# A change to a kernel

A Trainium2 kernel in raw Bass. Each change is traced through the code before it is run; then its result is given, and at the end why.

## The inputs

From the reference program:

~~~python
D_MODEL = 1024
BATCH = 1
SEQ = 512
DEPTH = 2
HEAD_DIM = 64
N_HEADS_A = 6
DILATED_PATTERNS = ((128, 1), (512, 4), (2048, 16))
N_HEADS_B = 6
Q_LORA_RANK = 384
KV_LORA_RANK = 256
QK_NOPE_DIM = 64
QK_ROPE_DIM = 32
V_HEAD_DIM = 64
ROPE_BASE = 10000.0
MLA_Q_BLOCK = 128
N_HEADS_C = 4
GRID_W = 64
NA_ROWS = 8
NA_COLS = 16
NA_COL_BLOCK = 16
NA_COL_SPAN = 32
WIDTH_A = N_HEADS_A * HEAD_DIM
WIDTH_B = N_HEADS_B * V_HEAD_DIM
WIDTH_C = N_HEADS_C * HEAD_DIM
MIX_WIDTH = WIDTH_A + WIDTH_B + WIDTH_C
SPLIT_SIZES = (WIDTH_A, WIDTH_A, WIDTH_A, Q_LORA_RANK, KV_LORA_RANK, QK_ROPE_DIM, WIDTH_C, WIDTH_C, WIDTH_C)
IN_COLS = sum(SPLIT_SIZES)
D_FF = 2816
N_EXPERTS = 8
TOP_K = 2
D_FF_EXPERT = 3584
MOE_BLOCK = 128
RMS_EPS = 1e-6
NEG_INF = -1e30
kernel_name = "hybrid_dilated_mla_neighbourhood_moe_encoder"
_drawn_inputs = setup_inputs
def setup_inputs(seed: int = 0) -> dict:
    key = jax.random.key(seed)
    ks = jax.random.split(key, 24)
    f32 = jnp.float32
    n_dense = (DEPTH + 1) // 2
    n_moe = DEPTH // 2
    res = (2 * DEPTH) ** -0.5
    def normal(k, shape, fan_in, gain=1.0):
        return jax.random.normal(k, shape, f32) * (gain * fan_in ** -0.5)
    def norm_gain(k, shape):
        return 1.0 + 0.02 * jax.random.normal(k, shape, f32)
    return {
        "x": jax.random.normal(ks[0], (BATCH, SEQ, D_MODEL), f32),
        "g_mix": norm_gain(ks[1], (DEPTH, D_MODEL)),
        "w_in": normal(ks[2], (DEPTH, D_MODEL, IN_COLS), D_MODEL),
        "g_q": norm_gain(ks[3], (DEPTH, Q_LORA_RANK)),
        "g_kv": norm_gain(ks[4], (DEPTH, KV_LORA_RANK)),
        "w_uq": normal(ks[5], (DEPTH, Q_LORA_RANK, N_HEADS_B * (QK_NOPE_DIM + QK_ROPE_DIM)), Q_LORA_RANK),
        "w_ukv": normal(ks[6], (DEPTH, KV_LORA_RANK, N_HEADS_B * (QK_NOPE_DIM + V_HEAD_DIM)), KV_LORA_RANK),
        "rpb": 0.1 * jax.random.normal(ks[7], (DEPTH, N_HEADS_C, 2 * NA_ROWS - 1, 2 * NA_COLS - 1), f32),
        "g_out_a": norm_gain(ks[8], (DEPTH, WIDTH_A)),
        "g_out_b": norm_gain(ks[9], (DEPTH, WIDTH_B)),
        "g_out_c": norm_gain(ks[10], (DEPTH, WIDTH_C)),
        "w_o": normal(ks[11], (DEPTH, MIX_WIDTH, D_MODEL), MIX_WIDTH, res),
        "g_ffn": norm_gain(ks[12], (DEPTH, D_MODEL)),
        "w1": normal(ks[13], (n_dense, D_MODEL, D_FF), D_MODEL),
        "w3": normal(ks[14], (n_dense, D_MODEL, D_FF), D_MODEL),
        "w2": normal(ks[15], (n_dense, D_FF, D_MODEL), D_FF, res),
        "w_router": normal(ks[16], (n_moe, D_MODEL, N_EXPERTS), D_MODEL),
        "e_w1": normal(ks[17], (n_moe, N_EXPERTS, D_MODEL, D_FF_EXPERT), D_MODEL),
        "e_w3": normal(ks[18], (n_moe, N_EXPERTS, D_MODEL, D_FF_EXPERT), D_MODEL),
        "e_w2": normal(ks[19], (n_moe, N_EXPERTS, D_FF_EXPERT, D_MODEL), D_FF_EXPERT, res),
        "g_final": norm_gain(ks[20], (D_MODEL,)),
    }
def setup_inputs(seed=0):
    import zlib
    import numpy as np
    out = dict(_drawn_inputs(seed))
    spreads = {}
    factors = {'g_q': 5.59,
     'g_kv': 3.313,
     'g_out_a': 4.992,
     'g_out_b': 4.04,
     'g_out_c': 5.026,
     'g_ffn': 3.173,
     'g_final': 2.965}
    for name, (base, spread) in spreads.items():
        noise = np.random.default_rng([zlib.crc32(name.encode()), seed]).standard_normal(out[name].shape)
        drawn = base * np.exp(spread * noise) if base else spread * noise
        out[name] = __import__('jax').numpy.asarray(drawn.astype(out[name].dtype))
    for name, factor in factors.items():
        out[name] = (out[name] * factor).astype(out[name].dtype)
    return out
~~~

## The kernel

This version passes the check below. Parts that the changes do not touch are left out, as marked.

~~~python
from contextlib import ExitStack
import concourse.bass as bass
from concourse import mybir
F32 = mybir.dt.float32
F32R = mybir.dt.float32r
U32 = mybir.dt.uint32
I32 = mybir.dt.int32
ALU = mybir.AluOpType
ACT = mybir.ActivationFunctionType
AX = mybir.AxisListType
P = 128
SEQ, D, LAYERS = 512, 1024, 2
NT = SEQ // P
ND = D // P
HD = 64
HA, HB, HC = 6, 6, 4
NH = HA + HB + HC
RQ, RKV, ROPE = 384, 256, 32
QKB = HD + ROPE
WA, WB, WC = HA * HD, HB * HD, HC * HD
IN_COLS = 3 * WA + RQ + RKV + ROPE + 3 * WC
COL_QA, COL_KA, COL_VA = 0, WA, 2 * WA
COL_B = 3 * WA
COL_QC = COL_B + RQ + RKV + ROPE
COL_KC, COL_VC = COL_QC + WC, COL_QC + 2 * WC
DB = RQ + RKV + ROPE
DFF = 2816
NE, DFE = 8, 3584
GRID, NAR, NAC = 64, 8, 16
EPS = 1e-6
NEG = -1e30
STRIP = 2 * SEQ - P
UNIT = 2 * P
NU = (2 * SEQ) // UNIT + NE - 1
PADW = 128
RING = 6144
T_ID = 0
T_EPS = T_ID + P
T_COS = T_EPS + 1
T_SIN = T_COS + NT * HB * 16
T_DIST = T_SIN + NT * HB * 16
T_AMASK = T_DIST + STRIP
T_CMASK = T_AMASK + STRIP
T_TRI = T_CMASK + GRID
T_ONES = T_TRI + P
T_UNIT = T_ONES + P
T_E = T_UNIT + NU * NE
T_W = T_E + NE
PAIRS = [("A", 0), ("A", 1), ("A", 2), ("B", 0), ("B", 1), ("B", 2), ("C", 0), ("C", 1)]
STEPS = NH * NT
FT = DFF // P
FE = DFE // P
ARENA = 25472
ROWS = 2 * D
FC = 4
CHUNKS = FE // FC
SLOTS = 7
SLOT = ND * FC * P
PARTS = 3 * CHUNKS
EHS = 4
GIVEN_GU, GIVEN_FREE, GIVEN_Y, GIVEN_TURN = FE, 4, 4, 2
Y_TURNS = {2: (0, 1), 4: (2, 3)}
CLASSES = [128, 132, 136, 140, 144, 148, 152, 156, 160, 168, 176, 184, 192, 208, 224, 256]
HIGH = -(1 << 12)
WS = 3
VS = 3
GROUPS = [(0, WA), (WA, WA + WB), (WA + WB, D)]
CH = DFF // UNIT
SLOPES = [2.0 ** (-8.0 * (h + 1) / HA) for h in range(HA)]
QSCALE = {"A": HD ** -0.5, "B": QKB ** -0.5, "C": HD ** -0.5}
ROT = 6
def front_jobs():
    j = []
    for t in range(NT + 1):
        j += [(("hT", t, i), "AD"[i]) for i in range(2)] if t < NT else []
        j += [(("cb", t - 1, i), "AD"[i]) for i in range(2)] if t else []
    j += [(("v", t, i), "AD"[i]) for t in range(NT) for i in range(2)]
    j += [(("cT", t, i), "AD"[i]) for t in range(NT) for i in range(2)]
    j += [(("qn", t, i), "A") for t in range(NT) for i in range(2)]
    j += [(("kvn", t, i), "D") for t in range(NT) for i in range(2)]
    j += prep_jobs(0)
    j += [(("S", 0), "D"), (("S", 1), "D")]
    for g in range(STEPS):
        if g + 2 < STEPS:
            j.append((("S", g + 2), "X" if PAIRS[(g + 2) // 8][0] == "B" else "D"))
        j.append((("PT", g), "AD"[g % 2]))
        p, k = g // 8, g % 8
        if p + 1 < len(PAIRS):
            j += prep_at(p + 1, k)
    for t in range(NT + 1):
        j += [(("yT", t, i), "AD"[i]) for i in range(2)] if t < NT else []
        j += [(("op", t - 1, 0), "D")] if t else []
    return j
def second_norm_jobs(l):
    j = []
    for t in range(NT + 2):
        j += [(("op", t, 1), "D")] if t < NT else []
        j += [(("h2", t - 1, i), "AD"[i]) for i in range(2)] if 1 <= t <= NT else []
        j += [(("lg", t - 2), "D")] if t >= 2 and l == LAYERS - 1 else []
    return j
def prep_jobs(p):
    if PAIRS[p][0] == "B":
        return [(("qk", p, w, i), "D") for i in range(2) for w in range(2)]
    return [(("qk", p, w), "D") for w in range(2)]
def prep_at(p, k):
    js = prep_jobs(p)
    at = [1, 2, 3, 4] if len(js) == 4 else [1, 3]
    return [js[at.index(k)]] if k in at else []
def dense_jobs():
    j = [((m, f), "AD"[m == "u"]) for f in range(FT) for m in ("g", "u")]
    j += [(("d", i, t), "D") for i in range(2) for t in range(NT)]
    return j
def moe_front_jobs():
    return [(("lt",), "D"), (("rk",), "D")]
def split_order():
    order = [("w", 0), ("w", 1), ("x", 0), ("w", 2), ("x", 1), ("x", 2), ("x", 3)]
    order += [("w", j) for j in range(WS, 2 * FT)] + [("h", 0), ("v", 0), ("v", 1)]
    for f in range(1, FT):
        order += [("h", f), ("v", f + 1)]
    return order + [("v", n) for n in range(FT + 1, 2 * FT)]
SPLITS = split_order()
def split_of(kind, j):
    return SPLITS.index((kind, j))
class Jobs:
    def __init__(self):
        self.at, self.who, self.nth, self.count = {}, [], [], {"A": 0, "D": 0, "X": 0}
        self.exps = 0
        for l in range(LAYERS):
            for name, who in front_jobs() + second_norm_jobs(l) + (dense_jobs() if l == 0 else moe_front_jobs()):
                self.at[(l,) + name] = len(self.who)
                self.who.append(who)
                if who == "X":
                    self.nth.append(l * STEPS + name[1] + 1)
                else:
                    self.count[who] += 1
                    self.nth.append(self.count[who])
        self.n = len(self.who)
    def bank(self, *name):
        return self.at[name] % ROT
    def filled(self, *name):
        return self.at[name] + 1
    def emptied(self, *name):
        return self.nth[self.at[name]]
def trunk(nc, a):
    J = Jobs()
    ctx = ExitStack()
    with ctx:
        def sb(name, cols, dt=F32, rows=P):
            return ctx.enter_context(nc.sbuf_tensor(name, [rows, cols], dt))
        def sem(name):
            return ctx.enter_context(nc.semaphore(name))
        ps = ctx.enter_context(nc.psum_tensor("ps", [P, 8, 512], F32))
# ... lines 153 to 156 left out
        ring = sb("weight_ring", 2 * RING)
# ... lines 158 to 163 left out
        def part(n):
            s = off[0]
            off[0] += n
            assert off[0] <= ARENA, off[0]
            return A0[:, s:s + n]
        lat = part(NT * DB + 5 * SEQ)
        qk = part(2 * 2 * 2 * SEQ)
# ... lines 171 to 185 left out
        ql4 = q_low[:, :].rearrange("p (b h s) -> p b h s", b=2, h=2)
        qkh = qk_high[:, :].rearrange("p (b w h s) -> p b w h s", b=2, w=2, h=2)
        kl4 = k_low[:, :].rearrange("p (b h s) -> p b h s", b=2, h=2)
        cn = lat[:, 0:NT * DB].rearrange("p (t c) -> p t c", t=NT)
        cT = lat[:, NT * DB:].rearrange("p (k s) -> p k s", k=5)
        on = lat[:, 0:NT * D].rearrange("p (t d) -> p t d", t=NT)
# ... lines 192 to 220 left out
        at = (FT + 22) * SEQ
        high = A0[:, at:at + 2 * D].rearrange("p (b k c) -> p b k c", b=2, k=ND)
# ... lines 223 to 236 left out
        at = 4 * D + (SLOTS - 3) * SLOT
# ... lines 238 to 247 left out
        XT = hT[:, 0:ND * UNIT].rearrange("p (k s) -> p k s", k=ND)
        back = A0[:, 0:8 * D].rearrange("p (n d) -> p n d", n=2 * NT)
        used = [0]
        def rt(*shape):
            n = 1
            for d in shape:
                n *= d
            v = gains[:, 2 * D + used[0]:2 * D + used[0] + n]
            used[0] += n
            return v.rearrange("p (a b) -> p a b", a=shape[0]) if len(shape) == 2 else v
# ... lines 258 to 270 left out
        rows_dram = nc.dram_tensor("rows_by_slot", [(NU + 2) * UNIT, D], F32).ap()
        y_dram = nc.dram_tensor("results_by_slot", [(NU + 1) * UNIT, D], F32).ap()
        pad_dram = nc.dram_tensor("padded_bias", [GRID, LAYERS * HC * 15, PADW], F32).ap()
# ... lines 274 to 278 left out
        rpb_in, pad_set, pad_out = sem("position_bias_loaded"), sem("pad_set"), sem("pad_stored")
        filled = sem("banks_filled")
        heads_high = sem("high_parts_of_heads_made")
        emptied = {"A": sem("banks_emptied_by_act"), "D": sem("banks_emptied_by_dve"), "X": sem("exponentials_done")}
        sq_done, rms_ready = sem("square_sums_done"), sem("rms_ready")
        h_ready = sem("normed_rows_ready")
        lat_ready = sem("latents_normed")
        rope_ready = sem("rope_done")
# ... lines 287 to 307 left out
        entries = []
        def wsrc(ap, c0, n):
            return ap[:, c0:c0 + n].rearrange("(k p) c -> p k c", p=P)
        def entry(key, loads, last):
            entries.append((key, loads, last))
        for l in range(LAYERS):
# ... lines 314 to 316 left out
                  (l, "v", NT - 1, 1))
            entry((l, "uq"), [(0, 3, HB * QKB, wsrc(w_uq, 0, HB * QKB)),
                              (3 * HB * QKB, 2, HB * P, wsrc(w_ukv, 0, HB * P))], (l, "kvn", NT - 1, 1))
            entry((l, "qkA"), [(0, 8, 2 * WA, wsrc(w_in, COL_QA, 2 * WA))], (l, "qk", 2, 1))
            entry((l, "qkC"), [(0, 8, 2 * WC, wsrc(w_in, COL_QC, 2 * WC))], (l, "qk", 7, 1))
            for i in range(2):
                entry((l, "o", i), [(0, 8, 512, wsrc(w_o, 512 * i, 512))], (l, "op", NT - 1, i))
            if l == 0:
# ... lines 325 to 337 left out
        for n, e in enumerate(entries):
            loads_to[n % 2] += 16 * len(e[1])
            full_at.append(loads_to[n % 2])
        def wview(key, i=0):
            n = n_of[key]
            o, k, c, _ = entries[n][1][i]
            s = (n % 2) * RING + o
            return ring[:, s:s + k * c].rearrange("p (k c) -> p k c", k=k)
        def layer_gains(l):
            return [(g_mix, a["g_mix"][l]), (g_ffn, a["g_ffn"][l]),
                    (g_out[:, 0:WA], a["g_out_a"][l]), (g_out[:, WA:WA + WB], a["g_out_b"][l]),
                    (g_out[:, WA + WB:], a["g_out_c"][l]), (g_q, a["g_q"][l]), (g_kv, a["g_kv"][l])]
        NG = 7
        block = ctx.enter_context(nc.Block())
        def parts_free(engine, kind, j):
            if kind == "w" and j >= WS:
                engine.wait_ge(filled, J.filled(0, "gu"[(j - WS) % 2], (j - WS) // 2))
            elif kind == "v" and j < VS:
                engine.wait_ge(filled, J.filled(0, "u", FT - 2 if j < 2 else FT - 1))
            elif kind == "v" and j - VS == FT - 1:
                engine.wait_ge(filled, J.filled(0, "d", 0, NT - 1))
            elif kind == "v":
                engine.wait_ge(w2_used, j - VS + 1 - (j - VS >= FT))
        @block.sync
        def _(sp):
# ... lines 363 to 381 left out
            L = LAYERS - 1
            def load_part(e, p):
                c, m = divmod(p, 3)
                if m < 2:
                    src = a[("e_w1", "e_w3")[m]][0][e][:, c * FC * P:(c + 1) * FC * P].rearrange("(k p) c -> p k c", p=P)
                    sp.dma_start(gate_up[p % SLOTS], src).then_inc(slot_in[p % SLOTS], 16)
                else:
                    src = a["e_w2"][0][e][c * FC * P:(c + 1) * FC * P, :].rearrange("(f p) c -> p f c", p=P)
                    sp.dma_start(down[p % SLOTS], src).then_inc(slot_in[p % SLOTS], 16)
            def slot_used(u, p):
                c, m = divmod(p, 3)
                sp.wait_ge(dn_done if m == 2 else gu_filled, u * FE + (c * FC + FC + GIVEN_GU))
# ... lines 394 to 501 left out
        def _(pe):
            pe.wait_ge(ident_in, 16)
            def take(*name):
                n = J.at[name]
                if n >= ROT:
                    pe.wait_ge(emptied[J.who[n - ROT]], J.nth[n - ROT])
                return ps[:, n % ROT, :]
            def arrived(key):
                n = n_of[key]
                pe.wait_ge(loaded[n % 2], full_at[n])
            def emptied_upto(*name):
                pe.wait_ge(emptied[J.who[J.at[name]]], J.emptied(*name))
            def turn(job, srcs):
                b = take(*job)
                for i, s in enumerate(srcs):
                    w = s.shape[1]
                    last = nc.tensor.transpose(b[0:w, i * P:(i + 1) * P], s, ident)
                last.then_inc(filled, 1)
            def rows_times(job, lhsT, w, kt, t, c0, n):
                b = take(*job)
                for k in range(kt):
                    last = nc.tensor.matmul(b[:, 0:n], lhsT[:, k, t * P:(t + 1) * P], w[:, k, c0:c0 + n],
                                            start=(k == 0), stop=(k == kt - 1))
                last.then_inc(filled, 1)
            def cols_times(job, w, c0):
                b = take(*job)
                for k in range(ND):
                    last = nc.tensor.matmul(b[:, :], w[:, k, c0:c0 + P], hT3[:, k, :],
                                            start=(k == 0), stop=(k == ND - 1))
                last.then_inc(filled, 1)
            def parts_made(n):
                pe.wait_ge(low_made, n + 1)
                pe.wait_ge(high_made, n + 1)
            def norm_turn(l, name, t):
                rows = h4 if name == "h2" else mixed
                pe.wait_ge(h_ready, (2 * l + (name == "h2")) * NT + t + 1)
                for i in range(2):
                    turn((l, name, t, i), [rows[:, t, (4 * i + k) * P:(4 * i + k + 1) * P] for k in range(4)])
            def turned_rows_stored(l, name, t):
                emptied_upto(l, name, t, 0)
                emptied_upto(l, name, t, 1)
            def prep(l, name):
                p, w = name[1], name[2]
                kind, pp = PAIRS[p]
                if kind == "B":
                    h = 2 * pp + name[3]
                    src = kvn4 if w else qn4
                    turn((l,) + name, [src[:, t, h, 0:QKB] for t in range(NT)])
                    return
                key = (l, "qk" + kind)
                arrived(key)
                cols_times((l,) + name, wview(key), (WA if kind == "A" else WC) * w + P * pp)
            def logits(t):
                turned_rows_stored(LAYERS - 1, "h2", t)
                b = take(LAYERS - 1, "lg", t)
                for k in range(ND):
                    last = nc.tensor.matmul(b[0:NE, 0:P], wr[:, k, :], hT3[:, k, t * P:(t + 1) * P],
                                            start=(k == 0), stop=(k == ND - 1))
                last.then_inc(filled, 1)
            for l in range(LAYERS):
                wb = wview((l, "b"))
# ... lines 563 to 590 left out
                def scores(g):
# ... lines 592 to 598 left out
                    if kind == "B":
# ... lines 600 to 602 left out
                        nc.tensor.matmul(b[:, :], ql4[0:QKB, p % 2, i, at], k, start=False, stop=False)
                        nc.tensor.matmul(b[:, :], q, k, start=False, stop=True).then_inc(filled, 1)
                        return
                    q = qkh[:, p % 2, 0, i, t * P:(t + 1) * P]
                    nc.tensor.matmul(b[:, :], q, kl4[:, p % 2, i, :], start=True, stop=False)
                    nc.tensor.matmul(b[:, :], q, qkh[:, p % 2, 1, i, :], start=False, stop=True).then_inc(filled, 1)
                scores(0)
                scores(1)
                def weigh(g):
                    h, t = divmod(g, NT)
                    p, i = divmod(h, 2)
                    kind, pp = PAIRS[p]
                    emptied_upto(l, "PT", g)
                    if t == 0 and l * NH + h >= 2:
                        pe.wait_ge(o_out, l * NH + h - 1)
                    ob = ps[:, ROT + h % 2, :]
                    for k in range(NT):
                        if kind == "B":
                            v = kvn4[:, k, 2 * pp + i, HD:160]
                        else:
                            c = P * pp + (WA if kind == "C" else 0)
                            v = vac3[:, k, c:c + P]
                        last = nc.tensor.matmul(ob[:, t * P:t * P + v.shape[1]], pt[:, g % 2, k * P:(k + 1) * P], v,
                                                start=(k == 0), stop=(k == NT - 1))
                    last.then_inc(pv_done, 1)
                for g in range(STEPS):
# ... lines 629 to 632 left out
                    turn((l, "PT", g), [pr[:, g % 3, k * P:(k + 1) * P] for k in range(NT)])
                    if g:
                        weigh(g - 1)
                    if p + 1 < len(PAIRS):
                        for name, _ in prep_at(p + 1, g % 8):
                            if PAIRS[p + 1][0] == "B":
                                pe.wait_ge(rope_ready, l + 1)
                            prep(l, name)
                weigh(STEPS - 1)
                arrived((l, "o", 0))
                for t in range(NT + 1):
                    if t < NT:
# ... lines 645 to 661 left out
                if l == 0:
                    for j in range(2 * FT):
                        b = take(l, "gu"[j % 2], j // 2)
                        parts_made(max(split_of("w", j), split_of("x", NT - 1)))
                        for k in range(ND):
                            for w, xx in ((1, xh3), (0, xl3), (0, xh3)):
                                last = nc.tensor.matmul(b, w5[:, j % WS, w, k, :], xx[:, k, :],
                                                        start=(k == 0 and w == 1), stop=(k == ND - 1 and xx is xh3 and w == 0))
                        last.then_inc(filled, 1)
                    for i in range(2):
                        banks = []
                        def product(f, t):
                            v = v_parts[(i * FT + f) % VS]
                            parts = ((hl3[f], 0), (hh3[:, f, :], 1), (hh3[:, f, :], 0))
                            for n, (h, j) in enumerate(parts):
                                last = nc.tensor.matmul(banks[t], h[:, t * P:(t + 1) * P], v[:, j, :],
                                                        start=(f == 0 and n == 0), stop=(f == FT - 1 and n == 2))
                            return last
# ... lines 680 to 722 left out
            def rows_turned(i):
                for k in range(2):
                    for r in range(2):
                        last = nc.tensor.transpose(ps[:, 6 + i % 2, (2 * k + r) * P:(2 * k + r + 1) * P],
                                                   rows[:, r, (2 * i + k) * P:(2 * i + k + 1) * P], ident)
                last.then_inc(turned, 1)
            def next_rows_turned(u, i):
                pe.wait_ge(rows_in, u * 16 + 16)
                pe.wait_ge(turn_out, u * 8 + (4 + i + 3 + GIVEN_TURN))
                rows_turned(i)
            def results_turned(u, i):
                pe.wait_ge(y_out, u * 4 + GIVEN_Y)
                pe.wait_ge(turn_out, u * 8 + (i + 3 + GIVEN_TURN))
                for r in range(2):
                    for k in range(2):
                        last = nc.tensor.transpose(ps[:, 6 + i % 2, (2 * r + k) * P:(2 * r + k + 1) * P],
                                                   yT[:, 2 * i + k, r * P:(r + 1) * P], ident)
                last.then_inc(turned, 1)
            def part_in(u, p):
                pe.wait_ge(slot_in[p % SLOTS], (u * (PARTS // SLOTS) + (p // SLOTS + 1)) * 16)
            def gate_up_step(u, f, n):
                c, i = divmod(f, FC)
                pe.wait_ge(gu_free, u * FE + (f - 1 + GIVEN_FREE))
                for m in range(2):
                    if i == 0:
                        part_in(u, 3 * c + m)
                    w = gate_up[(3 * c + m) % SLOTS]
                    for k in range(ND):
                        last = nc.tensor.matmul(ps[:, f % 2, m * UNIT:m * UNIT + n], w[:, k, i * P:(i + 1) * P],
                                                XT[:, k, 0:n], start=(k == 0), stop=(k == ND - 1))
                last.then_inc(gu_filled, 1)
# ... lines 754 to 785 left out
            def body_of(n):
                return f"unit_of_up_to_{n}"
# ... lines 788 to 813 left out
        def _(act):
            def bank(*name):
                act.wait_ge(filled, J.filled(*name))
                return ps[:, J.bank(*name), :]
            def copy_out(dst, job, n=512):
                nc.scalar.copy(dst, bank(*job)[:, 0:n]).then_inc(emptied["A"], 1)
            roots = [0, 0]
            def root(n):
                roots[0] += 1
                act.wait_ge(sq_done, roots[0])
                nc.scalar.activation(rms[:, 0:n], ssq[:, 0:n], ACT.Sqrt).then_inc(rms_ready, 1)
            links = [0]
            def square(src, col, scratch=hr[:, 1, :]):
                n = src.shape[1]
                if links[0]:
                    act.wait_ge(act_link, links[0])
                links[0] += 1
                nc.scalar.activation(scratch[:, 0:n], src, ACT.Square, scale=n ** -0.5,
                                     accum_out=ssq[:, col:col + 1]).then_inc(act_link, 1)
            def own_root(c0, c1):
                roots[1] += 1
                act.wait_ge(act_link, links[0])
                nc.scalar.activation(rms[:, c0:c1], ssq[:, c0:c1], ACT.Sqrt, bias=eps).then_inc(rms_ready, 1)
            def x_root(t, *scratch):
                square(x3[:, t, :], t, *scratch)
                own_root(t, t + 1)
            def group(l, i):
                c0, c1 = GROUPS[i]
                act.wait_ge(o_out, l * NH + c1 // HD)
                for t in range(NT):
                    square(on[:, t, c0:c1], 3 * t + i)
            act.wait_ge(ident_in, 16)
            def split(job):
                l, name, t, i = job
                return hT3[:, 4 * i:4 * i + 4, t * P:(t + 1) * P]
            def prep(l, name):
                p, w = name[1], name[2]
                kind, pp = PAIRS[p]
                if kind == "B":
                    b = bank(l, *name)
                    nc.scalar.copy(qkh[0:QKB, p % 2, w, name[3], :], b[0:QKB, :]).then_inc(heads_high, 1)
                    return
                b = bank(l, *name)
                for i in range(2):
                    own = slice(i * HD, (i + 1) * HD)
                    if w == 0:
                        last = nc.scalar.mul(qkh[own, p % 2, 0, i, :], b[own, :], QSCALE[kind])
                    else:
                        for to in (slice(0, HD), slice(HD, P)):
                            last = nc.scalar.copy(qkh[to, p % 2, 1, i, :], b[own, :])
                last.then_inc(heads_high, 1)
            def prep_mine(js, l):
                for name, who in js:
                    prep(l, name)
            def first_norm_turned(l, t):
                if t < NT:
                    copy_out(split((l, "hT", t, 0)), (l, "hT", t, 0))
                if t:
                    copy_out(cn[:, t - 1, 0:RQ], (l, "cb", t - 1, 0), RQ)
            def second_norm_turned(l, t):
                copy_out(split((l, "h2", t, 0)), (l, "h2", t, 0))
                if l == 0:
                    high_part("x", t)
            def high_part(kind, j):
# ... lines 878 to 887 left out
                src = high[:, n % 2] if kind in "xw" else high[:, n % 2].rearrange("p k c -> p (k c)")[:, 0:SEQ]
                nc.scalar.copy(dst, src).then_inc(high_made, 1)
            def expo(l, g):
                h, t = divmod(g, NT)
                act.wait_ge(nmax_ready, l * STEPS + g + 1)
                if l * STEPS + g >= 3:
                    ll, gg = divmod(l * STEPS + g - 3, STEPS)
                    act.wait_ge(filled, J.filled(ll, "PT", gg))
                if t == 0 and l * NH + h >= 2:
                    act.wait_ge(o_out, l * NH + h - 1)
                src = ps[:, J.bank(l, "S", g), :] if PAIRS[h // 2][0] == "B" else sc[:, g % 2, :]
                nc.scalar.activation(pr[:, g % 3, :], src, ACT.Exp, bias=nmx[:, g % 4:g % 4 + 1],
                                     accum_out=ls[:, h % 2, t:t + 1]).then_inc(emptied["X"], 1)
            for l in range(LAYERS):
# ... lines 902 to 918 left out
                        b = bank(l, "qn", t, i)
                        nc.scalar.mul(qn4[:, t, 3 * i:3 * i + 3, :], b[:, 0:3 * QKB], QSCALE["B"])\
                            .then_inc(emptied["A"], 1)
                prep_mine(prep_jobs(0), l)
                expo(l, 0)
                expo(l, 1)
                for g in range(STEPS):
                    if g % 2 == 0:
                        b = bank(l, "PT", g)
                        if l * STEPS + g >= 2:
                            act.wait_ge(pv_done, l * STEPS + g - 1)
                        nc.scalar.copy(pt[:, 0, :], b).then_inc(emptied["A"], 1)
                    if g + 2 < STEPS:
                        expo(l, g + 2)
                    if g // 8 + 1 < len(PAIRS):
                        prep_mine(prep_at(g // 8 + 1, g % 8), l)
                    if g in (HA * NT + 4, (HA + HB) * NT + 4):
                        group(l, 0 if g < (HA + HB) * NT else 1)
                group(l, 2)
# ... lines 938 to 967 left out
            def rows_out(u, i, before):
                act.wait_ge(turned, u * 8 + (before + i + 1))
                nc.scalar.copy(XT[:, 2 * i:2 * i + 2, :], ps[:, 6 + i % 2, :]).then_inc(turn_out, 1)
            def results_out(u, i):
                act.wait_ge(turned, u * 8 + (4 + i + 1))
                if i == 0:
                    act.wait_ge(y_stored, u * 16 + 16)
                nc.scalar.copy(yrow[:, :, 2 * P * i:2 * P * (i + 1)],
                               ps[:, 6 + i % 2, :].rearrange("p (r c) -> p r c", r=2)).then_inc(turn_out, 1)
                if i == 3:
                    act.wait_ge(turn_out, u * 8 + (8 + GIVEN_TURN))
                    act.dma_start(y_dram[bass.ds(u * UNIT, UNIT), :].rearrange("(b p) d -> p b d", p=P), yrow)\
                        .then_inc(y_stored, 16)
# ... lines 981 to 999 left out
        def _(dve):
            links = [0]
            def link(ins):
                links[0] += 1
                ins.then_inc(dve_link, 1)
                dve.wait_ge(dve_link, links[0])
            def bank(*name):
                dve.wait_ge(filled, J.filled(*name))
                return ps[:, J.bank(*name), :]
            def copy_out(dst, job, n=512):
                nc.vector.tensor_copy(dst, bank(*job)[:, 0:n]).then_inc(emptied["D"], 1)
            def square(src, scratch, col, width):
                link(nc.vector.tensor_tensor_reduce(scratch, src, src, 1.0 / width, 0.0, ALU.mult, ALU.add,
                                                    ssq[:, col:col + 1]))
            roots = [0]
            def roots_in(c0, c1):
                roots[0] += 1
                dve.wait_ge(rms_ready, roots[0])
                link(nc.vector.reciprocal(rr[:, c0:c1], rms[:, c0:c1]))
            def inverse(n):
                nc.vector.tensor_scalar(ssq[:, 0:n], ssq[:, 0:n], EPS, None, ALU.add).then_inc(sq_done, 1)
                roots_in(0, n)
            def norm_rows(l, name, gain, ready, between):
                out = h4 if name == "h2" else mixed
                def normed(t):
                    roots_in(t, t + 1)
                    nc.vector.scalar_tensor_tensor(out=out[:, t, :], in0=x3[:, t, :], scalar=rr[:, t:t + 1],
                                                   in1=gain, op0=ALU.mult, op1=ALU.mult).then_inc(h_ready, 1)
                if name == "h2":
                    for t in range(NT + 2):
# ... lines 1030 to 1051 left out
                        if t < NT:
                            copy_out(hT3[:, 4:8, t * P:(t + 1) * P], (l, name, t, 1))
                        between(t - 1)
            def prep_mine(js, l):
                for name, who in js:
                    if who != "D":
                        continue
                    p = name[1]
                    b = bank(l, *name)
                    highs[0] += 1
                    dve.wait_ge(heads_high, highs[0])
                    if PAIRS[p][0] == "B":
                        low = (kl4 if name[2] else ql4)[0:QKB, p % 2, name[3], :]
                        nc.vector.tensor_tensor(low, b[0:QKB, :], qkh[0:QKB, p % 2, name[2], name[3], :], ALU.subtract)\
                            .then_inc(emptied["D"], 1)
                        continue
                    for i in range(2):
                        own = slice(i * HD, (i + 1) * HD)
                        high = qkh[own, p % 2, name[2], i, :]
                        if name[2] == 0:
                            other = slice((1 - i) * HD, (2 - i) * HD)
                            last = nc.vector.scalar_tensor_tensor(out=qkh[other, p % 2, 0, i, :], in0=b[own, :],
                                                                  scalar=QSCALE[PAIRS[p][0]], in1=high,
                                                                  op0=ALU.mult, op1=ALU.subtract)
                        else:
                            for to in (slice(0, HD), slice(HD, P)):
                                last = nc.vector.tensor_tensor(kl4[to, p % 2, i, :], b[own, :], high, ALU.subtract)
                    last.then_inc(emptied["D"], 1)
            highs = [0]
            def row_max(l, g):
                h, t = divmod(g, NT)
                kind = PAIRS[h // 2][0]
                b = bank(l, "S", g)
                if l * STEPS + g >= 4:
                    dve.wait_ge(emptied["X"], l * STEPS + g - 3)
                m = mx[:, g % 4:g % 4 + 1]
                if kind == "B":
                    link(nc.vector.tensor_reduce(m, b, AX.X, ALU.max))
                else:
                    n = h if kind == "A" else h - HB
                    if t == 0:
                        dve.wait_ge(strip_ready, l * (HA + HC) + n + 1)
                    if l * STEPS + g >= 2:
                        dve.wait_ge(emptied["X"], l * STEPS + g - 1)
                    s = SEQ - P - P * t
                    nc.vector.tensor_tensor_reduce(sc[:, g % 2, :], b, st[:, n % 2, s:s + SEQ], 1.0, NEG * 4,
                                                   ALU.add, ALU.max, m).then_inc(emptied["D"], 1)
                    dve.wait_ge(emptied["D"], J.emptied(l, "S", g))
                nc.vector.tensor_scalar(nmx[:, g % 4:g % 4 + 1], m, -1.0, None, ALU.mult).then_inc(nmax_ready, 1)
            def head_out(l, h):
                p, i = divmod(h, 2)
                kind, pp = PAIRS[p]
                dve.wait_ge(emptied["X"], l * STEPS + NT * h + NT)
                link(nc.vector.reciprocal(rl[:, h % 2, :], ls[:, h % 2, :]))
                dve.wait_ge(pv_done, l * STEPS + NT * h + NT)
                c = ROPE if kind == "B" else HD * i
                o = ps[:, ROT + h % 2, :].rearrange("p (t c) -> p t c", t=NT)[:, :, c:c + HD]
                r = rl[:, h % 2, :].unsqueeze(2).to_broadcast([P, NT, HD])
                nc.vector.tensor_tensor(on[:, :, h * HD:(h + 1) * HD], o, r, ALU.mult).then_inc(o_out, 1)
            def rotate(x1, x2, cos, sin, n):
                w = [sc_flat[:, i * 384:i * 384 + n * 16].rearrange("p (n c) -> p n c", c=16) for i in range(2)]
                w += [st_flat[:, i * 384:i * 384 + n * 16].rearrange("p (n c) -> p n c", c=16) for i in range(2)]
                for dst, s, f in ((w[0], x1, cos), (w[1], x2, sin), (w[2], x1, sin), (w[3], x2, cos)):
                    last = nc.vector.tensor_tensor(dst, s, f, ALU.mult)
                link(last)
                nc.vector.tensor_tensor(x1, w[0], w[1], ALU.subtract)
                return nc.vector.tensor_tensor(x2, w[2], w[3], ALU.add)
            sc_flat = soft[:, 5 * SEQ:7 * SEQ]
            st_flat = soft[:, 3 * SEQ:5 * SEQ]
            def add_to_x(l, job, t, i):
                xs = x3[:, t, 512 * i:512 * i + 512]
                nc.vector.tensor_tensor(xs, bank(l, *job), xs, ALU.add).then_inc(emptied["D"], 1)
# ... lines 1124 to 1156 left out
            def attention_added(t):
                add_to_x(l, ("op", t, 1), t, 1)
                if l == 0 and t < WS:
                    low_part("w", t)
            def second_norm_between(t):
                if 1 <= t <= NT:
                    copy_out(hT3[:, 4:8, (t - 1) * P:t * P], (l, "h2", t - 1, 1))
                    if l == 0:
                        low_part("x", t - 1)
                if t >= 2 and l == LAYERS - 1:
                    logits_out(t - 2)
            def logits_out(t):
                V.tensor_copy(logitT[:, t * P:(t + 1) * P], bank(LAYERS - 1, "lg", t)[0:NE, 0:P])\
                    .then_inc(emptied["D"], 1)
            tt, V = nc.vector.tensor_tensor, nc.vector
            for l in range(LAYERS):
                def latent(t):
                    copy_out(cn[:, t, RQ:DB], (l, "cb", t, 1), RKV + ROPE)
# ... lines 1175 to 1188 left out
                for t in range(NT):
# ... lines 1190 to 1192 left out
                    nc.vector.scalar_tensor_tensor(out=kv, in0=kv, scalar=rr[:, NT + t:NT + t + 1],
                                                   in1=g_kv, op0=ALU.mult, op1=ALU.mult).then_inc(lat_ready, 1)
                for t in range(NT):
                    copy_out(vac3[:, t, WA:WA + WC], (l, "v", t, 1), WC)
# ... lines 1197 to 1202 left out
                for t in range(NT):
                    for i in range(2):
                        b = bank(l, "kvn", t, i)[:, 0:3 * P].rearrange("p (h w c) -> p h w c", h=3, w=2)
                        kv = kvn4[:, t, 3 * i:3 * i + 3, :]
                        nc.vector.tensor_copy(kv[:, :, 0:HD], b[:, :, 0, :])
                        nc.vector.tensor_copy(kv[:, :, QKB:160], b[:, :, 1, :]).then_inc(emptied["D"], 1)
                prep_mine(prep_jobs(0), l)
                for t in range(NT):
                    nc.vector.tensor_copy(kvn4[:, t, :, HD:QKB], kr[:, t, :].unsqueeze(1).to_broadcast([P, HB, ROPE]))
                dve.wait_ge(emptied["A"], J.emptied(l, "qn", NT - 1, 1))
                q3 = qn.rearrange("p (n c) -> p n c", c=QKB)
                cosq = tab[:, T_COS:T_SIN].rearrange("p (n c) -> p n c", c=16)
                sinq = tab[:, T_SIN:T_DIST].rearrange("p (n c) -> p n c", c=16)
                rotate(q3[:, :, HD:HD + 16], q3[:, :, HD + 16:QKB], cosq, sinq, NT * HB).then_inc(rope_ready, 1)
                dve.wait_ge(rope_ready, l + 1)
                row_max(l, 0)
                row_max(l, 1)
                for g in range(STEPS):
                    if g + 2 < STEPS:
                        row_max(l, g + 2)
                    if g % 2 == 1:
                        b = bank(l, "PT", g)
                        if l * STEPS + g >= 2:
                            dve.wait_ge(pv_done, l * STEPS + g - 1)
                        nc.vector.tensor_copy(pt[:, 1, :], b).then_inc(emptied["D"], 1)
                    if g % NT == 1 and g > 1:
                        head_out(l, g // NT - 1)
                    if g // 8 + 1 < len(PAIRS):
                        prep_mine(prep_at(g // 8 + 1, g % 8), l)
                head_out(l, NH - 1)
                dve.wait_ge(o_out, (l + 1) * NH)
                roots_in(0, 3 * NT)
# ... lines 1235 to 1246 left out
                if l == 0:
                    nc.vector.memset(small[:, 255:256], 0.0).then_inc(gains_free, 1)
                    for f in range(FT):
                        low_part("w", 2 * f + WS)
# ... lines 1251 to 1286 left out
            V.tensor_copy(tile_cnt, b[:, P:P + NT * NE].rearrange("p (t e) -> p t e", t=NT)).then_inc(emptied["D"], 1)
# ... lines 1288 to 1310 left out
            def over(v):
                return v.unsqueeze(1).to_broadcast([P, NU, NE])
# ... lines 1313 to 1363 left out
    for at, f in ((T_COS, np.cos), (T_SIN, np.sin)):
# ... lines 1365 to 1379 left out
_INS = ["x", "g_mix", "w_in", "g_q", "g_kv", "w_uq", "w_ukv", "rpb", "g_out_a", "g_out_b", "g_out_c", "w_o",
        "g_ffn", "w1", "w3", "w2", "w_router", "e_w1", "e_w3", "e_w2", "g_final"]
def kernel(**inputs):
# ... lines 1383 to 1388 left out
    for name in _INS + ["tables"]:
        v = shape_tables() if name == "tables" else _np.ascontiguousarray(inputs[name])
        arrays[f"in_{name}_dram"] = v
        aps[name] = nc.dram_tensor(f"in_{name}_dram", v.shape, _mybir.dt.from_np(v.dtype), kind="ExternalInput").ap()
    aps["out"] = nc.dram_tensor("out_0_dram", (1, SEQ, D), F32, kind="ExternalOutput").ap()
# ... lines 1394 to 1397 left out
~~~

## The check

Each version is built for the chip and then run in the instruction-level simulator with its race detector on. The run must end, and the outputs must be finite and agree with the reference within bounds. A version can fail by a data race, a semaphore race, a deadlock, NaN or inf, wrong values, a read of memory that it has not written, or a refusal by the build. The simulator fills memory that was never written with NaN and refuses most reads of bytes that still belong to an earlier tile.

## Change 1, to the kernel above

~~~diff
--- before.py
+++ after.py
@@ -100,12 +100,18 @@
     return j
 def prep_jobs(p):
     if PAIRS[p][0] == "B":
-        return [(("qk", p, w, i), "D") for i in range(2) for w in range(2)]
-    return [(("qk", p, w), "D") for w in range(2)]
+        return [(("qk", p, w, i), "Q") for i in range(2) for w in range(2)]
+    return [(("qk", p, w), "Q") for w in (1, 0)]
 def prep_at(p, k):
     js = prep_jobs(p)
     at = [1, 2, 3, 4] if len(js) == 4 else [1, 3]
     return [js[at.index(k)]] if k in at else []
+HIGH_AT = {1: [(1, 0)], 2: [(1, 1)], 3: [(0, 0), (0, 1)]}
+LOW_AT = {1: [(1, 0)], 2: [(1, 1)], 3: [(0, 0)], 4: [(0, 1)]}
+def parts_at(p, k, table):
+    if PAIRS[p][0] == "B":
+        return [name[2:] for name, _ in prep_at(p, k)]
+    return table.get(k, [])
 def dense_jobs():
     j = [((m, f), "AD"[m == "u"]) for f in range(FT) for m in ("g", "u")]
     j += [(("d", i, t), "D") for i in range(2) for t in range(NT)]
@@ -123,7 +129,7 @@
     return SPLITS.index((kind, j))
 class Jobs:
     def __init__(self):
-        self.at, self.who, self.nth, self.count = {}, [], [], {"A": 0, "D": 0, "X": 0}
+        self.at, self.who, self.nth, self.count = {}, [], [], {"A": 0, "D": 0, "X": 0, "Q": 0}
         self.exps = 0
         for l in range(LAYERS):
             for name, who in front_jobs() + second_norm_jobs(l) + (dense_jobs() if l == 0 else moe_front_jobs()):
@@ -279,7 +285,8 @@
         rpb_in, pad_set, pad_out = sem("position_bias_loaded"), sem("pad_set"), sem("pad_stored")
         filled = sem("banks_filled")
         heads_high = sem("high_parts_of_heads_made")
-        emptied = {"A": sem("banks_emptied_by_act"), "D": sem("banks_emptied_by_dve"), "X": sem("exponentials_done")}
+        emptied = {"A": sem("banks_emptied_by_act"), "D": sem("banks_emptied_by_dve"), "X": sem("exponentials_done"),
+                   "Q": sem("head_parts_split")}
         sq_done, rms_ready = sem("square_sums_done"), sem("rms_ready")
         h_ready = sem("normed_rows_ready")
         lat_ready = sem("latents_normed")
@@ -317,8 +324,8 @@
                   (l, "v", NT - 1, 1))
             entry((l, "uq"), [(0, 3, HB * QKB, wsrc(w_uq, 0, HB * QKB)),
                               (3 * HB * QKB, 2, HB * P, wsrc(w_ukv, 0, HB * P))], (l, "kvn", NT - 1, 1))
-            entry((l, "qkA"), [(0, 8, 2 * WA, wsrc(w_in, COL_QA, 2 * WA))], (l, "qk", 2, 1))
-            entry((l, "qkC"), [(0, 8, 2 * WC, wsrc(w_in, COL_QC, 2 * WC))], (l, "qk", 7, 1))
+            entry((l, "qkA"), [(0, 8, 2 * WA, wsrc(w_in, COL_QA, 2 * WA))], (l, "qk", 2, 0))
+            entry((l, "qkC"), [(0, 8, 2 * WC, wsrc(w_in, COL_QC, 2 * WC))], (l, "qk", 7, 0))
             for i in range(2):
                 entry((l, "o", i), [(0, 8, 512, wsrc(w_o, 512 * i, 512))], (l, "op", NT - 1, i))
             if l == 0:
@@ -523,12 +530,13 @@
                     last = nc.tensor.matmul(b[:, 0:n], lhsT[:, k, t * P:(t + 1) * P], w[:, k, c0:c0 + n],
                                             start=(k == 0), stop=(k == kt - 1))
                 last.then_inc(filled, 1)
-            def cols_times(job, w, c0):
-                b = take(*job)
-                for k in range(ND):
+            def cols_times(job, w, c0, ks):
+                b = take(*job) if 0 in ks else ps[:, J.bank(*job), :]
+                for k in ks:
                     last = nc.tensor.matmul(b[:, :], w[:, k, c0:c0 + P], hT3[:, k, :],
                                             start=(k == 0), stop=(k == ND - 1))
-                last.then_inc(filled, 1)
+                if ND - 1 in ks:
+                    last.then_inc(filled, 1)
             def parts_made(n):
                 pe.wait_ge(low_made, n + 1)
                 pe.wait_ge(high_made, n + 1)
@@ -540,7 +548,7 @@
             def turned_rows_stored(l, name, t):
                 emptied_upto(l, name, t, 0)
                 emptied_upto(l, name, t, 1)
-            def prep(l, name):
+            def prep(l, name, ks=range(ND)):
                 p, w = name[1], name[2]
                 kind, pp = PAIRS[p]
                 if kind == "B":
@@ -550,7 +558,7 @@
                     return
                 key = (l, "qk" + kind)
                 arrived(key)
-                cols_times((l,) + name, wview(key), (WA if kind == "A" else WC) * w + P * pp)
+                cols_times((l,) + name, wview(key), (WA if kind == "A" else WC) * w + P * pp, ks)
             def logits(t):
                 turned_rows_stored(LAYERS - 1, "h2", t)
                 b = take(LAYERS - 1, "lg", t)
@@ -633,11 +641,15 @@
                     turn((l, "PT", g), [pr[:, g % 3, k * P:(k + 1) * P] for k in range(NT)])
                     if g:
                         weigh(g - 1)
-                    if p + 1 < len(PAIRS):
+                    if p + 1 < len(PAIRS) and PAIRS[p + 1][0] == "B":
                         for name, _ in prep_at(p + 1, g % 8):
-                            if PAIRS[p + 1][0] == "B":
-                                pe.wait_ge(rope_ready, l + 1)
+                            pe.wait_ge(rope_ready, l + 1)
                             prep(l, name)
+                    elif p + 1 < len(PAIRS):
+                        for name, _ in prep_at(p + 1, g % 8 + 1):
+                            prep(l, name, range(0, ND // 2))
+                        for name, _ in prep_at(p + 1, g % 8):
+                            prep(l, name, range(ND // 2, ND))
                 weigh(STEPS - 1)
                 arrived((l, "o", 0))
                 for t in range(NT + 1):
@@ -846,25 +858,23 @@
             def split(job):
                 l, name, t, i = job
                 return hT3[:, 4 * i:4 * i + 4, t * P:(t + 1) * P]
-            def prep(l, name):
-                p, w = name[1], name[2]
-                kind, pp = PAIRS[p]
-                if kind == "B":
-                    b = bank(l, *name)
-                    nc.scalar.copy(qkh[0:QKB, p % 2, w, name[3], :], b[0:QKB, :]).then_inc(heads_high, 1)
-                    return
-                b = bank(l, *name)
-                for i in range(2):
-                    own = slice(i * HD, (i + 1) * HD)
-                    if w == 0:
-                        last = nc.scalar.mul(qkh[own, p % 2, 0, i, :], b[own, :], QSCALE[kind])
-                    else:
-                        for to in (slice(0, HD), slice(HD, P)):
-                            last = nc.scalar.copy(qkh[to, p % 2, 1, i, :], b[own, :])
+            def high_of_head(l, p, w, i):
+                own = slice(i * HD, (i + 1) * HD)
+                if PAIRS[p][0] == "B":
+                    b = bank(l, "qk", p, w, i)
+                    last = nc.scalar.copy(qkh[0:QKB, p % 2, w, i, :], b[0:QKB, :])
+                elif w == 0:
+                    b = bank(l, "qk", p, w)
+                    last = nc.scalar.mul(qkh[own, p % 2, 0, i, :], b[own, :], QSCALE[PAIRS[p][0]])
+                else:
+                    b = bank(l, "qk", p, w)
+                    for to in (slice(0, HD), slice(HD, P)):
+                        last = nc.scalar.copy(qkh[to, p % 2, 1, i, :], b[own, :])
                 last.then_inc(heads_high, 1)
-            def prep_mine(js, l):
-                for name, who in js:
-                    prep(l, name)
+            def prep_high(l, p, ks):
+                for k in ks:
+                    for w, i in parts_at(p, k, HIGH_AT):
+                        high_of_head(l, p, w, i)
             def first_norm_turned(l, t):
                 if t < NT:
                     copy_out(split((l, "hT", t, 0)), (l, "hT", t, 0))
@@ -919,7 +929,7 @@
                         b = bank(l, "qn", t, i)
                         nc.scalar.mul(qn4[:, t, 3 * i:3 * i + 3, :], b[:, 0:3 * QKB], QSCALE["B"])\
                             .then_inc(emptied["A"], 1)
-                prep_mine(prep_jobs(0), l)
+                prep_high(l, 0, range(8))
                 expo(l, 0)
                 expo(l, 1)
                 for g in range(STEPS):
@@ -931,7 +941,7 @@
                     if g + 2 < STEPS:
                         expo(l, g + 2)
                     if g // 8 + 1 < len(PAIRS):
-                        prep_mine(prep_at(g // 8 + 1, g % 8), l)
+                        prep_high(l, g // 8 + 1, [g % 8])
                     if g in (HA * NT + 4, (HA + HB) * NT + 4):
                         group(l, 0 if g < (HA + HB) * NT else 1)
                 group(l, 2)
@@ -1052,31 +1062,31 @@
                         if t < NT:
                             copy_out(hT3[:, 4:8, t * P:(t + 1) * P], (l, name, t, 1))
                         between(t - 1)
-            def prep_mine(js, l):
-                for name, who in js:
-                    if who != "D":
-                        continue
-                    p = name[1]
-                    b = bank(l, *name)
-                    highs[0] += 1
-                    dve.wait_ge(heads_high, highs[0])
-                    if PAIRS[p][0] == "B":
-                        low = (kl4 if name[2] else ql4)[0:QKB, p % 2, name[3], :]
-                        nc.vector.tensor_tensor(low, b[0:QKB, :], qkh[0:QKB, p % 2, name[2], name[3], :], ALU.subtract)\
-                            .then_inc(emptied["D"], 1)
-                        continue
-                    for i in range(2):
-                        own = slice(i * HD, (i + 1) * HD)
-                        high = qkh[own, p % 2, name[2], i, :]
-                        if name[2] == 0:
-                            other = slice((1 - i) * HD, (2 - i) * HD)
-                            last = nc.vector.scalar_tensor_tensor(out=qkh[other, p % 2, 0, i, :], in0=b[own, :],
-                                                                  scalar=QSCALE[PAIRS[p][0]], in1=high,
-                                                                  op0=ALU.mult, op1=ALU.subtract)
-                        else:
-                            for to in (slice(0, HD), slice(HD, P)):
-                                last = nc.vector.tensor_tensor(kl4[to, p % 2, i, :], b[own, :], high, ALU.subtract)
-                    last.then_inc(emptied["D"], 1)
+            def low_of_head(l, p, w, i):
+                highs[0] += 1
+                dve.wait_ge(heads_high, highs[0])
+                own, other = slice(i * HD, (i + 1) * HD), slice((1 - i) * HD, (2 - i) * HD)
+                if PAIRS[p][0] == "B":
+                    b = bank(l, "qk", p, w, i)
+                    low = (kl4 if w else ql4)[0:QKB, p % 2, i, :]
+                    nc.vector.tensor_tensor(low, b[0:QKB, :], qkh[0:QKB, p % 2, w, i, :], ALU.subtract)\
+                        .then_inc(emptied["Q"], 1)
+                    return
+                b = bank(l, "qk", p, w)
+                high = qkh[own, p % 2, w, i, :]
+                if w == 0:
+                    last = nc.vector.scalar_tensor_tensor(out=qkh[other, p % 2, 0, i, :], in0=b[own, :],
+                                                          scalar=QSCALE[PAIRS[p][0]], in1=high,
+                                                          op0=ALU.mult, op1=ALU.subtract)
+                else:
+                    for to in (slice(0, HD), slice(HD, P)):
+                        last = nc.vector.tensor_tensor(kl4[to, p % 2, i, :], b[own, :], high, ALU.subtract)
+                if i:
+                    last.then_inc(emptied["Q"], 1)
+            def prep_low(l, p, ks):
+                for k in ks:
+                    for w, i in parts_at(p, k, LOW_AT):
+                        low_of_head(l, p, w, i)
             highs = [0]
             def row_max(l, g):
                 h, t = divmod(g, NT)
@@ -1206,7 +1216,7 @@
                         kv = kvn4[:, t, 3 * i:3 * i + 3, :]
                         nc.vector.tensor_copy(kv[:, :, 0:HD], b[:, :, 0, :])
                         nc.vector.tensor_copy(kv[:, :, QKB:160], b[:, :, 1, :]).then_inc(emptied["D"], 1)
-                prep_mine(prep_jobs(0), l)
+                prep_low(l, 0, range(8))
                 for t in range(NT):
                     nc.vector.tensor_copy(kvn4[:, t, :, HD:QKB], kr[:, t, :].unsqueeze(1).to_broadcast([P, HB, ROPE]))
                 dve.wait_ge(emptied["A"], J.emptied(l, "qn", NT - 1, 1))
@@ -1225,10 +1235,10 @@
                         if l * STEPS + g >= 2:
                             dve.wait_ge(pv_done, l * STEPS + g - 1)
                         nc.vector.tensor_copy(pt[:, 1, :], b).then_inc(emptied["D"], 1)
-                    if g % NT == 1 and g > 1:
+                    if g % NT == 2 and g > 2:
                         head_out(l, g // NT - 1)
                     if g // 8 + 1 < len(PAIRS):
-                        prep_mine(prep_at(g // 8 + 1, g % 8), l)
+                        prep_low(l, g // 8 + 1, [g % 8])
                 head_out(l, NH - 1)
                 dve.wait_ge(o_out, (l + 1) * NH)
                 roots_in(0, 3 * NT)
~~~

### Trace

1. The diff in order.
- `prep_jobs`: class "Q"; A/C pairs list w=1 before w=0. `HIGH_AT`, `LOW_AT`, `parts_at` are new.
- `Jobs.count` and `emptied` gain "Q", semaphore `head_parts_split`.
- The ring entries `qkA` and `qkC` end at (qk,2,0) and (qk,7,0).
- `cols_times` takes a range `ks`: bank taken at k=0, `filled` raised at k=7. PE `prep` passes it on, and the step loop does half a projection one step early.
- ACT: `high_of_head` and `prep_high`, one head at a time into `qkh`, `heads_high` per head.
- DVE: `low_of_head` and `prep_low` into `kl4`, `ql4`, `qkh`; "Q" raised once per job.
- `head_out` moves from g%4==1 to g%4==2.

2. Job order against PE order. Jobs per step are S(g+2), PT(g), then `prep_at(p+1,k)`. For an A/C pair, w=1 sits at k=1 and w=0 at k=3. At k=0, `prep_at(p+1, 1)` issues k-tiles 0..3. At k=1, `prep_at(p+1, 2)` is empty and tiles 4..7 of w=1 follow. At k=2 the first half of w=0 is issued, at k=3 its second half. At k=7, `prep_at(p+1,8)` is empty. `filled` rises only under `if ND - 1 in ks`, after S and PT of the job's own step, so the count keeps job order. B pairs use turns, at their own step.

3. Does the early take reach a bank still occupied? At g=0, numbering back from qk(1,1): PT1, S3, PT0, S2, S1, S0. `n-6` is S0, released by DVE's `row_max(0)` before its loop. At a later k=0, back from the job: PT(g+1), S(g+3), PT(g), S(g+2), PT(g-1), S(g+1). S(g+1) is emptied at DVE step g-1, or by `expo(g+1)` at ACT step g-1 during a B pair. At k=2, `n-6` is PT of k=1, which DVE copies at step 1. None needs PE work later than the take, so this wait closes without a cycle.

4. What happens to the half-finished sum? Between halves PE writes S, PT and `ob`. S(g+3) and PT(g+1) are n-2 and n-1, hence other banks modulo 6, and `ob` is in banks 6 and 7. The Trainium skill page on PSUM says a first matmul clears the written bits of its own bank and quadrants only. The second half has `start=(k == 0)` false and accumulates. `hT3` stays the layer's normed rows throughout.

5. Release of qk banks. At DVE, w=1 parts come at k=1 and k=2, with "Q" on `if i:`, so at k=2. Its next user is six jobs on: S(k2), PT(k2), S(k3), PT(k3), qk(w=0), S at k=4. That `take` waits on Q. w=0 is released at k=4; its bank is next used by PT at k=6. Both releases precede the use with no dependence on it. For B, each of the four jobs raises Q once. For A/C, once per w. `nth` counts one per job in the same order.

6. Is the read of the bank by ACT finished when Q rises? Low (w,1) waits `heads_high >= highs[0]`, the count reached by high (w,1), the last ACT reader of that bank. High order is (1,0),(1,1),(0,0),(0,1), as is low order. B takes `name[2:]`=(w,i) from one list on both sides. Four increments per pair on each side, so counts agree, also for `range(8)` in the prologue.

7. ACT and DVE may now read one bank together: high (1,1) reads `b[64:128]` while low (1,0) reads `b[0:64]`. The same happens with high (0,1) and low (0,0). The Trainium skill's PSUM page names bank × 32-partition quadrant as the unit of collision and reports different quadrants of a bank running clean. Quadrants 0,1 against 2,3 do not meet. For B each head has its own job, and the `take` of the next job in the same bank waits for Q.

8. SBUF overlap within a pair. High (0,0) writes `qkh[0:64]` of head 0, and low (0,0) writes partitions 64..127 of head 0, after that high. High (0,1) writes 64..127 of head 1, a different i. High (1,i) writes both halves of w=1; low (1,i) reads its own half after the semaphore and writes `kl4`. No byte overlaps unordered.

9. Reuse of `p % 2` buffers. Every writer first runs `bank(l,"qk",...)`. The job is filled at step k=1 of pair p or later, after S(8p+3), so all scores of pair p-1 are complete on PE's in-order matmuls. The moved ACT and DVE parts come later still.

10. What do the scores wait on? The wait in `scores` is left out, as are the calls of the first pair's PE prep. Whether the former names the last job generically cannot be read. It must already distinguish three-part and four-part names, and `emptied_upto` follows `J.who` to Q. Nothing printed contradicts it.

11. Ring. `qkA` is last read by (qk,2,0), whose second half is at k=3, after w=1; its `filled` covers both. The same holds for (qk,7,0). The first half asks `arrived` one step earlier; `qkC` shares a half with `uq`, which ends at kvn, long past. Both keys exist in `J.at`.

12. "D" without the qk jobs. DVE raises D in the loop by S(g+2) when not B, then PT for odd g. Jobs list them alike. `row_max` waits `J.emptied(l,"S",g)`, which uses the reduced count. Final value per layer matches because both sides drop the same jobs.

13. `head_out`. g=6,10,...,62 give heads 0..14, then head 15 after the loop: sixteen `o_out`. `expo(4h)` runs in ACT step 4h-2 and waits for head h-2, given at DVE step 4h-2. Does that close a cycle? DVE first does `row_max(4h)`, needing S(4h) from PE step 4h-2 and exponentials through 4h-2; then `head_out` needs `pv_done` through 4h-5, from PE step 4h-4. None needs `expo(4h)`. `weigh(4h)` comes at PE step 4h+1. ACT `group` at g=28 needs head 5, from DVE step 26; at g=52 head 11, from step 50. No cycle.

14. Operands. `nc.scalar.mul`, copies and `scalar_tensor_tensor` keep their old shapes, start partitions 0 or 64, with one PSUM input. Every new slice is written by the high before the low reads it. One extra semaphore; no SBUF growth.

15. Weighing. No printed line yields a fault. The riskiest new access is the concurrent read of one bank in step 7, closed by `own` giving disjoint quadrants and by `dve.wait_ge(heads_high, highs[0])`. The remaining doubt is the unseen wait in `scores`. The forecast is that the version passes.

Verdict before the run: it passes the check (chance of passing: 86 in 100).

### Result

The version passed the check. It also gave the right result on a Trainium2 chip.

## Why change 1 passed

A near version failed with a data race:

~~~text
RaceCondition: Single-core race (core 0)
WRITE(weight_ring) without proper synchronization with prior op READ(weight_ring) which is PE instruction #371, but this WRITE is only synchronized with PE instructions through #360. The current op is SDMA packets on HWDGE queue of SP (qSPDynamicHW) engines 0,1,2,3,4,5,6,7,8,9,10,11,12,13,14,15 (#14 on engine 0).
Prior Instruction I-1063 :  PE Matmult wait:S[banks_emptied_by_dve]>=41 out=[dt.float32@ps_set+512:[[4096, 128], [1, 512]]] in=[dt.float32@hT_set:[[4096, 128], [1, 512]], dt.float32@weight_ring_set+6400:[[12288, 128], [1, 128]]] start_tensor_calc=True stop_tensor_calc=False tile_size=(128, 128) tile_position=(0, 0) 
[cut]
~~~

From that version to this one:

~~~diff
--- before.py
+++ after.py
@@ -325,6 +325,6 @@
             entry((l, "uq"), [(0, 3, HB * QKB, wsrc(w_uq, 0, HB * QKB)),
                               (3 * HB * QKB, 2, HB * P, wsrc(w_ukv, 0, HB * P))], (l, "kvn", NT - 1, 1))
-            entry((l, "qkA"), [(0, 8, 2 * WA, wsrc(w_in, COL_QA, 2 * WA))], (l, "qk", 2, 1))
-            entry((l, "qkC"), [(0, 8, 2 * WC, wsrc(w_in, COL_QC, 2 * WC))], (l, "qk", 7, 1))
+            entry((l, "qkA"), [(0, 8, 2 * WA, wsrc(w_in, COL_QA, 2 * WA))], (l, "qk", 2, 0))
+            entry((l, "qkC"), [(0, 8, 2 * WC, wsrc(w_in, COL_QC, 2 * WC))], (l, "qk", 7, 0))
             for i in range(2):
                 entry((l, "o", i), [(0, 8, 512, wsrc(w_o, 512 * i, 512))], (l, "op", NT - 1, i))
~~~

The change turns the order of an A or C pair's projections round: `for w in (1, 0)`. So w=0 is now the last reader of the `qkA` and `qkC` weights, and each ring entry must name it as last: `(l, "qk", 2, 0)` and `(l, "qk", 7, 0)`. `filled` rises for a projection only when `ND - 1 in ks`, so reaching the count of w=0 covers both of its halves and all of w=1.

The near version kept `(l, "qk", 2, 1)`, now the earlier of the two, and failed on `weight_ring`. Its prior read sits at +6400, which is `RING` + 256, the column `P * pp` of w=0 with pp=2. Job ("qk", 2, 0) has index 79, hence bank 1 (`ps_set+512`). Its sixth predecessor is PT of g=9, DVE's 41st release, the wait printed. From #360, two score matmuls, four transposes and four of `weigh` lead to #371, the k=0 matmul of w=0. The SP load, likely of `("o", 0)`, which takes the same ring half, was ordered only through #360, the end of w=1. The rule that an overwrite must wait for the last read is the message's; which read is last comes from the code.

The trace in hindsight. The forecast was right. Step 11 decided it: "`qkA` is last read by (qk,2,0), whose second half is at k=3", with `filled` covering both projections. The near run confirms that this place was the live risk, though step 15 ranked the shared bank of step 7 above it. Recounted: the sixth predecessors in step 3, the bank users in step 5, and step 13's fifteen heads at g=6 to 62 plus one after the loop. Step 10 rested on the left-out wait in `scores`; the pass shows that it suits the new order in the simulator, and the chip run gave the right result. Step 11's claim about the two ring halves follows from the printed entry order.

To carry over. When a change reorders jobs that read one prefetched weight buffer, check that the job named as the buffer's last reader is still the last in the new order, and that its semaphore rises only after its final partial step.
